# A change to a kernel

A Trainium2 kernel in Tile. Each change is traced through the code before it is run; then its result is given, and at the end why.

## The inputs

From the reference program:

~~~python
D_MODEL = 1024
BATCH = 1
SEQ = 2048
DEPTH = 1
DEC_BATCH = 8
DEC_SEQ = 16
PAST_LEN = 1024
CHUNK = 64
Q_BLOCK = 128
D_MIX = D_MODEL
SB_WIDTH = D_MIX // 2
SB_HEAD_DIM = 64
SB_HEADS = SB_WIDTH // SB_HEAD_DIM
HG_WIDTH = D_MIX - SB_WIDTH
HG_HEAD_DIM = 128
HG_HEADS = HG_WIDTH // HG_HEAD_DIM
SPLIT_WIDTHS = [SB_WIDTH] * 4 + [HG_WIDTH] * 4
D_IN = sum(SPLIT_WIDTHS)
DEEPNORM_ALPHA = (2 * DEPTH) ** 0.25
DEEPNORM_BETA = (8 * DEPTH) ** -0.25
LN_EPS = 1e-5
RMS_EPS = 1e-6
kernel_name = "stickbreak_hgrn2_deepnorm_stream_step"
_first_inputs = setup_inputs
_narrow_inputs = setup_inputs
~~~

The reference program's inputs, by name, type and shape:

~~~text
x_prompt: float32 [1, 2048, 1024]
x_sample: float32 [8, 16, 1024]
cache_k: float32 [1, 8, 8, 1024, 64]
cache_v: float32 [1, 8, 8, 1024, 64]
state_s: float32 [1, 8, 4, 128, 128]
w_in: float32 [1, 1024, 4096]
w_out: float32 [1, 1024, 1024]
lb_logits: float32 [2, 512]
hgrn_norm_g: float32 [1, 512]
ln_g: float32 [1, 1024]
ln_b: float32 [1, 1024]
~~~

## The kernel

This version passes the check below. Parts that the changes do not touch are left out, as marked.

~~~python
from contextlib import ExitStack
import numpy as np
import concourse.bass as bass
import concourse.tile as tile
from concourse import mybir
from concourse._compat import with_exitstack
F32 = mybir.dt.float32
F32R = mybir.dt.float32r
U8 = mybir.dt.uint8
AF = mybir.ActivationFunctionType
ALU = mybir.AluOpType
PSUM = bass.MemoryType.PSUM
DRAM = bass.MemoryType.DRAM
P = 128
DM = 1024
KT = DM // P
T = 2048
NB, TS = 8, 16
PAST = 1024
H, DH = 8, 64
HG, DG = 4, 128
ALPHA = 2.0 ** 0.25
LN_EPS = 1e-5
RMS_EPS = 1e-6
LEVELS = (1, 2, 4, 8, 16, 32, 64)
BLK = 32
EB = 2
PRE = 2
NL = LEVELS.index(BLK)
TW = 384
TX = T + P
CW = 512
PASSES = ((0, 4), (4, 6), (6, 8))
HRATE = 1.0
SRATE = 0.95
CRATE = 2
ORATE = 0.9
QA, KA, VA, GA, QH, FH, IH, GH = (512 * i for i in range(8))
def constants():
    i = np.arange(P)
    s, t = i[:, None], i[None, :]
    x = s ^ t
    lev = np.stack([(s < t) & (x >= m) & (x < 2 * m) for m in LEVELS[:NL]] + [s == t], 1)
    f = lambda a: np.ascontiguousarray(a, dtype=np.float32)
    c = {
        "ident": f(s == t),
        "ntri": f(np.where(t < s, 0.0, -2.0 ** 66)),
        "levels": f(lev),
        "tri16": f(np.arange(TS)[None, :] < (i % TS)[:, None]),
        "hmask": f((i // TS)[:, None] == np.arange(H)[None, :]),
    }
    return c
@with_exitstack
def stream_step_kernel(ctx: ExitStack, tc: tile.TileContext, x_prompt, x_sample, cache_k, cache_v, state_s,
                       w_in, w_out, lb_logits, hgrn_norm_g, ln_g, ln_b,
                       ident_d, ntri_d, levels_d, tri16_d, hmask_d,
                       y_prompt, y_sample, k_prompt, v_prompt, s_prompt, k_sample, v_sample, s_sample):
    nc = tc.nc
    ctx.enter_context(tc.manual_schedule())
    mm, act, dve, pool, dma = nc.tensor.matmul, nc.scalar, nc.vector, nc.gpsimd, nc.sync
    ALLOC = lambda name, bufs=1, **k: tc.tile_pool(name=name, bufs=bufs, **({} if "space" in k and k["space"] == DRAM
                                                                             else {"reuse_waits": "tile"}), **k)
    f32 = lambda ap: ap.bitcast(F32)
    cst = ctx.enter_context(ALLOC("cst"))
    scr = ctx.enter_context(ALLOC("scr", space=DRAM))
    ident = cst.tile([P, P], F32, name="ident")
    dma.dma_start(ident, ident_d)
    identr = cst.tile([P, P], F32R, name="identr")
    ntri = cst.tile([P, P], F32R, name="ntri")
    ones = cst.tile([P, P], F32R, name="ones")
    pool.memset(f32(ones), 1.0)
    lev = cst.tile([P, NL + 1, P], U8, name="lev")
    hmask = cst.tile([P, H], F32, name="hmask")
    qT_d = scr.tile([4, 2, P, TX], F32, name="qT_d")
    kT_d = scr.tile([4, 2, P, TX], F32, name="kT_d")
    gT_d = scr.tile([4, P, TX], F32, name="gT_d")
    ks_d = scr.tile([P, 512], F32, name="ks_d")
    vs_d = scr.tile([P, 512], F32, name="vs_d")
    v_d = scr.tile([TX, H, P], F32, name="v_d")
    mx_d = [scr.tile([P, TX], F32, name=f"mx_d{e}") for e in range(KT)]
    nhalf = cst.tile([P, 4], F32, name="nhalf")
    pool.memset(nhalf, -0.5)
    vecs = cst.tile([P, 12], F32, name="vecs")
    lb = cst.tile([P, HG], F32, name="lb")
    oml = cst.tile([P, HG], F32, name="oml")
    ng = vecs[:, 8:12]
    def copy(eng, dst, src):
        if eng is act:
            act.copy(dst, src)
        elif eng is pool:
            pool.tensor_scalar(dst, src, 1.0, None, ALU.mult)
        else:
            eng.tensor_copy(dst, src)
    def split(eng_hi, eng_lo, hi, lo, src):
        copy(eng_hi, hi, src)
        eng_lo.tensor_tensor(lo, src, f32(hi), ALU.subtract)
    late = []
    def defer(fn, n=2):
        late.append([n, fn])
    def tick():
        for d in late:
            d[0] -= 1
        while late and late[0][0] <= 0:
            late.pop(0)[1]()
    def rsqrt(dst, src, scale, eps):
        pool.tensor_scalar(dst, src, scale, eps, ALU.mult, ALU.add)
        pool.tensor_tensor(dst, dst, nhalf[:, :dst.shape[1]], ALU.pow)
    def bc(ap, n):
        return ap.unsqueeze(2).to_broadcast([ap.shape[0], ap.shape[1], n])
    LZ = 3
    LS = 2
    SB = 2 * LZ + 2
    PB = 4
    GO = 1
    jobs = [(h, g0, g1) for g0, g1 in PASSES for h in range(H)]
    units = []
    first = {}
    for job, (h, g0, g1) in enumerate(jobs):
        first[job] = len(units)
        for G in range(g0, g1):
            first.setdefault((h, G // 2), len(units))
            nk = (2 * G + 2) * P
            for lo in range((nk - 1) // CW * CW, -1, -CW):
                units.append((job, G, lo, min(lo + CW, nk), lo + CW >= nk, lo == 0))
    NU = len(units)
    NS = 90
    HOLD = 1
    MG = 1
    SH0 = pool
    SH1 = dve
    KE = pool
    WE = dve
    SE = dve
    Ks, Vs, Qs, Gs, Os, U = {}, {}, {}, {}, {}, {}
    todo = {}
    later, later2, later3 = [], [], []
    def at(step, fn):
        todo.setdefault(max(step, -LZ - 9), []).append(fn)
    def load_k(job, i):
        h, g0, g1 = jobs[job]
        c = (g1 - 1) // 4 - i
        if c < 0:
            return
        if i == 0:
            Ks[job] = (wn if job == 0 else stk).tile([P, T], F32R, name="kst", tag="kst" if job else "wh")
        p, o = h // 2, (h % 2) * DH
        cs = slice(c * 1024, min((c + 1) * 1024, g1 * 256))
        for r in range(2):
            dma.dma_start(f32(Ks[job])[r * DH:(r + 1) * DH, cs], kT_d[p][r, o:o + DH, cs])
    def load_v(job, i):
        h, g0, g1 = jobs[job]
        c = (g1 - 1) // 4 - i
        if c < 0:
            return
        if i == 0:
            Vs[job] = stk.tile([P, 16, P], F32R, name="vst", tag="vst")
        b0, b1 = c * 8, min((c + 1) * 8, g1 * 2)
        dma.dma_start(f32(Vs[job])[:, b0:b1], v_d[b0 * P:b1 * P, h, :].rearrange("(b p) c -> p b c", p=P))
    def load_q(h, g):
        p, o = h // 2, (h % 2) * DH
        if h == g == 0:
            Qs["pre"] = wn.tile([P, 2, 2, 512], F32R, name="qr", tag="wl")
        q = Qs["pre"][:, g] if h == 0 and g < 2 else qk.tile([P, 2, 512], F32R, name="qr", tag="qr")
        cs = slice(g * 512, (g + 1) * 512)
        for r in range(2):
            dma.dma_start(f32(q)[r * DH:(r + 1) * DH], qT_d[p][:, o:o + DH, cs].rearrange("a d t -> d a t"))
        Qs[(h, g)] = q
    hg_ctx, wn_ctx = ExitStack(), ExitStack()
    wn = wn_ctx.enter_context(ALLOC("wn", side="right"))
    with ExitStack() as ph:
        E = lambda *a, **k: ph.enter_context(ALLOC(*a, **k))
        R = lambda *a, **k: hg_ctx.enter_context(ALLOC(*a, side="right", **k))
        hp = R("hp", 2)
        hw = R("hw", 2)
        stp = R("stp")
        xt = E("xt")
        wp = E("wp", 2)
        xr = E("xr", 2)
        ev = E("ev", 2)
        st = [[stp.tile([P, P], F32, name=f"st{h}_{j}") for j in range(2)] for h in range(HG)]
        pp = E("pp", 2, space=PSUM)
        pt = R("pt", 2, space=PSUM)
        psc = R("psc", 2, space=PSUM)
        pho = R("pho", 2, space=PSUM)
        x_s = x_sample.rearrange("b t d -> (b t) d")
        TILES = {0: [(0, 384), (384, 384), (768, 384)], 1: [(0, 384), (384, 384), (768, 256)]}
        def tok0(half, t):
            return T if half == 0 and t >= 1024 else half * 1024 + t
        def spans(half, t0, n):
            if half == 0 and t0 + n > 1024:
                return [(0, t0, 1024 - t0), (1024 - t0, T, t0 + n - 1024)]
            return [(0, half * 1024 + t0, n)]
        A = [(KA, 0), (QA, 0), (VA, 0), (GA, 0), (VA, 2), (KA, 1), (QA, 1), (GA, 1),
             (KA, 2), (QA, 2), (GA, 2), (KA, 3), (QA, 3), (GA, 3)]
        order = []
        for half in range(2):
            a = list(A)
            take = [3, 3, 2, 6]
            for h in range(HG):
                if h % 2 == 0:
                    order.append((half, IH, h))
                order += [(half, sec, h) for sec in (FH, QH, GH)]
                order += [(half, *a.pop(0)) for _ in range(take[h])]
        wide = lambda sec: sec in (VA, IH)
        loads = []
        for i, (half, sec, j) in enumerate(order):
            for c in range(2 if wide(sec) else 1):
                loads.append((i, c))
        raws = {}
        nload = [0]
        def load_raw(upto):
            while nload[0] < len(loads) and nload[0] < upto:
                i, c = loads[nload[0]]
                half, sec, j = order[i]
                c0 = sec + j * P
                if wide(sec):
                    r = wp.tile([P, 4, 2 * P], F32, name="wr", tag="wr")
                    dma.dma_start(r, w_in[0][c * 512:(c + 1) * 512, c0:c0 + 2 * P].rearrange("(k p) c -> p k c", p=P))
                else:
                    r = wp.tile([P, KT, P], F32, name="wr", tag="wr")
                    dma.dma_start(r, w_in[0][:, c0:c0 + P].rearrange("(k p) c -> p k c", p=P))
                raws[(i, c)] = r
                nload[0] += 1
        wts = {}
        first_load = {}
        for n_, (i, c) in enumerate(loads):
            first_load.setdefault(i, n_)
        def split_w(i):
            if i >= len(order):
                return
            w = wide(order[i][1])
            m = 2 if w else 1
            hi = (wn if w else wp).tile([P, KT, m * P], F32R, name="wh", tag="wh", bufs=1 if w else 2)
            lo = (wn if w else wp).tile([P, KT, m * P], F32R, name="wl", tag="wl", bufs=1 if w else 2)
            for c in range(m):
# ... lines 236 to 238 left out
                for e in range(2):
                    ks, kr = slice(4 * c + n * e, 4 * c + n * e + n), slice(n * e, n * e + n)
                    split(act, dve if i == 0 and e else pool, hi[:, ks], lo[:, ks], r[:, kr])
            wts[i] = hi, lo
        xT = {}
        xraw = {}
        def load_x(half, b):
            if b >= (9 if half == 0 else 8) or (half, b) in xraw:
                return
            r = xr.tile([P, DM], F32, name=f"x{half}_{b}", tag="x")
            t = tok0(half, b * P)
            dma.dma_start(r, x_s if t == T else x_prompt[0, t:t + P, :])
            xraw[(half, b)] = r
        def prep_x(half, i):
            t0, n = TILES[half][i]
            xh = xt.tile([P, KT, TW], F32R, name="xh", tag=f"xh{i}")
            xl = xt.tile([P, KT, TW], F32R, name="xl", tag=f"xl{i}")
            xT[i] = xh, xl
            for b in range(t0 // P, (t0 + n) // P):
# ... lines 258 to 260 left out
                for k4 in range(2):
                    ps = pt.tile([P, 4, P], F32, name="xT", tag="pt")
                    for k in range(4):
                        c = (k4 * 4 + k) * P
                        nc.tensor.transpose(ps[:, k], r[:, c:c + P], ident)
                    o = b * P - t0
                    dst = lambda z: z[:, k4 * 4:k4 * 4 + 4, o:o + P]
                    split(act, dve, dst(xh), dst(xl), ps)
                    yield
        def pe_T(i, o, n, w):
            (wh, wl), (xh, xl) = w, xT[i]
            for k in range(KT):
                mm(o, wh[:, k], xh[:, k, :n], start=k == 0, stop=False)
                mm(o, wh[:, k], xl[:, k, :n], start=False, stop=False)
                mm(o, wl[:, k], xh[:, k, :n], start=False, stop=k == KT - 1)
                if k in (2, 5):
                    yield
        def pe_N(i, o, b, w):
            (wh, wl), (xh, xl) = w, xT[i]
            ts = slice(b * P, (b + 1) * P)
            for k in range(KT):
                mm(o, xh[:, k, ts], wh[:, k], start=k == 0, stop=False)
                mm(o, xh[:, k, ts], wl[:, k], start=False, stop=False)
                mm(o, xl[:, k, ts], wh[:, k], start=False, stop=k == KT - 1)
                if k == 3:
                    yield
        def silu_to(dst, o, n, scalar=None):
            sg = ev.tile([P, TW], F32, name="sg", tag="sg", bufs=1)
            act.activation(sg[:, :n], o, AF.Sigmoid)
            if scalar is None:
                dve.tensor_tensor(dst, o, sg[:, :n], ALU.mult)
            else:
                dve.scalar_tensor_tensor(dst, o, scalar, sg[:, :n], ALU.mult, ALU.mult)
        def evac_T(half, sec, j, i, o, n, hg):
            t0 = TILES[half][i][0]
            if sec == FH:
                f = hg["f"][:, t0:t0 + n]
                act.activation(f, o, AF.Sigmoid)
                dve.tensor_scalar(f, f, oml[:, j:j + 1], lb[:, j:j + 1], ALU.mult, ALU.add)
            elif sec == QH:
# ... lines 301 to 303 left out
            else:
                e = ev.tile([P, TW], F32, name="ev", tag="ev")
# ... lines 306 to 308 left out
                else:
                    e2 = ev.tile([P, 2, TW], F32R, name="e2", tag="e2", bufs=EB)
                    eh, el = e2[:, 0], e2[:, 1]
                    split(act, dve, eh[:, :n], el[:, :n], o)
                    d = (qT_d if sec == QA else kT_d)[j]
                    out = [(d[0], f32(eh)), (d[1], f32(el))]
                    if sec == KA:
                        act.copy(e[:, :n], o)
                for a, c, m in spans(half, t0, n):
                    for d, r in out:
# ... lines 319 to 321 left out
        def k_natural(half, j, t0, n, e):
            nb = n // P
            ps = pt.tile([P, 4, P], F32, name="kn", tag="pt")
            for b in range(nb):
                nc.tensor.transpose(ps[:, b], e[:, b * P:(b + 1) * P], ident)
            kn = ev.tile([P, 3, P], F32, name="kn", tag="kn")
            act.copy(kn[:, :nb], ps[:, :nb])
            defer(lambda: k_store(half, j, t0, n, kn))
        def k_store(half, j, t0, n, kn):
            for a, c, m in spans(half, t0, n):
                b0, bn = a // P, m // P
                if c == T:
                    dma.dma_start(ks_d[:, j * P:(j + 1) * P], kn[:, b0])
                    continue
                for hh in range(2):
                    dma.dma_start(k_prompt[0, 0, 2 * j + hh, c:c + m].rearrange("(b p) d -> p b d", p=P),
                                  kn[:, b0:b0 + bn, hh * DH:(hh + 1) * DH])
        def evac_N(half, sec, j, i, b, o, hg):
# ... lines 340 to 344 left out
            vt = ev.tile([P, 256], F32, name="vt", tag="kn")
            vs = ev.tile([P, 4, 2, DH], F32R, name="vs", tag="e2", bufs=EB)
            o4 = o.rearrange("t (h d) -> t h d", d=DH)
            if tok0(half, t) < T:
                split(act, dve, vs[:, :, 0], vs[:, :, 1], o4)
            act.copy(vt, o)
            defer(lambda: v_store(j, tok0(half, t), vt, vs))
        def v_store(j, r0, vt, vs):
            if r0 < T:
                dma.dma_start(v_d[r0:r0 + P, 2 * j:2 * j + 4], f32(vs).rearrange("t h a d -> t h (a d)"))
            v3 = vt.rearrange("t (h d) -> t h d", d=DH)
            if r0 == T:
                dma.dma_start(vs_d[:, j * P:j * P + 256], vt)
            if r0 < T:
                dma.dma_start(v_prompt[0, 0, 2 * j:2 * j + 4, r0:r0 + P].rearrange("h t d -> t h d"), v3)
        def hgrn(half, h, hg, t0, nch):
            n = nch * P
            smp = half == 0 and t0 + n > 1024
            npr = nch - 1 if smp else nch
            c0 = t0 // P
            q, f, g = (hg[a][:, t0:t0 + n] for a in "qfg")
            iv = lambda c: hg["i"][:, c0 + c]
            ch = lambda a, c: a[:, c * P:(c + 1) * P]
            if smp:
                s0 = xr.tile([P, NB, P], F32, name="s0", tag="x")
                dma.dma_start(s0, state_s[0, :, h].rearrange("b d e -> d b e"))
            kS = hw.tile([P, TW], F32, name="kS", tag="kS")[:, :n]
            dve.tensor_scalar(kS, f, -1.0, 1.0, ALU.mult, ALU.add)
            sc = hw.tile([P, 3, P], F32, name="sc", tag="sc")
            dp = hw.tile([P, TW], F32, name="dp", tag="kN")[:, :n]
            dh = hw.tile([P, TW], F32R, name="dh", tag="dh")[:, :n]
            dl = hw.tile([P, TW], F32R, name="dl", tag="dl")[:, :n]
# ... lines 377 to 380 left out
            def scores(k):
                ps = psc.tile([P, 4, P], F32, name="ps", tag="ps")
                for c in range(k):
                    mm(ps[:, c], ch(kS, c), ch(q, c), start=True, stop=True)
                return ps[:, :k]
            tot = f
            tot16 = None
            for li, m in enumerate(LEVELS):
                k = nch if m < TS else npr
                if m < BLK:
                    ps = scores(k)
                    dve.copy_predicated(sc[:, :k], lev[:, li:li + 1].to_broadcast([P, k, P]), ps)
                else:
                    ps = psc.tile([P, 4, P], F32, name="ps", tag="ps")
                    for s0_ in range(0, P, 2 * m):
                        for c in range(k):
                            mm(ps[s0_:s0_ + m, c, :m], kS[:, c * P + s0_:c * P + s0_ + m],
                               q[:, c * P + s0_ + m:c * P + s0_ + 2 * m], start=True, stop=True)
                    for s0_ in range(0, P, 2 * m):
                        dve.tensor_copy(sc[s0_:s0_ + m, :k, s0_ + m:s0_ + 2 * m], ps[s0_:s0_ + m, :k, :m])
                nn = k * P
                q4 = q[:, :nn].rearrange("p (b two m) -> p b two m", two=2, m=m)
                k4 = kS[:, :nn].rearrange("p (b two m) -> p b two m", two=2, m=m)
                t3 = tot[:, :nn // m].rearrange("p (b two) -> p b two", two=2)
                dve.tensor_tensor(q4[:, :, 1], q4[:, :, 1], bc(t3[:, :, 0], m), ALU.mult)
                dve.tensor_tensor(k4[:, :, 0], k4[:, :, 0], bc(t3[:, :, 1], m), ALU.mult)
                nt = hw.tile([P, TW // 2 // m], F32, name=f"tot{m}", tag=f"tot{m}")[:, :nn // (2 * m)]
                dve.tensor_tensor(nt, t3[:, :, 0], t3[:, :, 1], ALU.mult)
                tot = nt
                if m == 8:
                    tot16 = nt
                if m == 2:
                    copy(act, dh, dp)
                if m == 4:
                    pool.tensor_tensor(dl, dp, f32(dh), ALU.subtract)
                yield
            ps = psc.tile([P, 4, P], F32, name="ps", tag="ps")[:, :nch]
            mm(ps, ones, dh, start=True, stop=False)
            mm(ps, ones, dl, start=False, stop=True)
            dve.copy_predicated(sc[:, :nch], lev[:, NL:NL + 1].to_broadcast([P, nch, P]), ps)
            pk = pt.tile([P, 4, P], F32, name="pk", tag="pt")
            for c in range(nch):
                nc.tensor.transpose(pk[:, c], ch(kS, c), ident)
            kN = hw.tile([P, 3, P], F32, name="kN", tag="kN")
            act.copy(kN[:, :nch], pk[:, :nch])
            if smp:
                qz = xr.tile([P, NB, P], F32, name="qz", tag="x")
                pool.memset(qz, 0.0)
                for b in range(NB):
                    pool.tensor_copy(qz[:, b, b * TS:(b + 1) * TS], ch(q, npr)[:, b * TS:(b + 1) * TS])
            yield
            po = pho.tile([P, 4, P], F32, name="po", tag="po")
            pu = pt.tile([P, 4, P], F32, name="pu", tag="pt")
            for c in range(npr):
                mm(pu[:, c], kN[:, c], iv(c), start=True, stop=True)
            olds = []
            tmp = hw.tile([P, 2, P], F32, name="stt", tag="stt")
            cur = st[h][(c0 // 3 + half) % 2]
            for c in range(npr):
                olds.append(cur)
                new = tmp[:, c] if c < npr - 1 else st[h][(c0 // 3 + half + 1) % 2]
                if half == 0 and c0 + c == 0:
                    dve.tensor_copy(new, pu[:, c])
                else:
                    dve.scalar_tensor_tensor(new, cur, tot[:, c:c + 1], pu[:, c], ALU.mult, ALU.add)
                cur = new
            yield
            for c in range(npr):
                only = half == 0 and c0 + c == 0
                mm(po[:, c], sc[:, c], iv(c), start=True, stop=only)
                if not only:
                    mm(po[:, c], ch(q, c), olds[c], start=False, stop=True)
            if smp:
                c = npr
                mm(po[:, c], sc[:, c], iv(c), start=True, stop=False)
                for b in range(NB):
                    mm(po[:, c], qz[:, b], s0[:, b], start=False, stop=b == NB - 1)
            ms = hw.tile([P, 4], F32, name="ms", tag="ms")
            sq = hw.tile([P, P], F32, name="sq", tag="sq", bufs=1)
            for c in range(nch):
                act.activation(sq, po[:, c], AF.Square, accum_out=ms[:, c:c + 1])
            yield
            rs = hw.tile([P, 4], F32, name="rs", tag="rs")
            rsqrt(rs[:, :nch], ms[:, :nch], 1.0 / DG, RMS_EPS)
            yield
            on = hw.tile([P, 3, P], F32, name="on", tag="on", bufs=1)
            dve.tensor_tensor(on[:, :nch], po[:, :nch], bc(rs[:, :nch], P), ALU.mult)
            yield
            pq = pt.tile([P, 4, P], F32, name="pq", tag="pt")
            for c in range(nch):
                nc.tensor.transpose(pq[:, c], on[:, c], ident)
            mo = hw.tile([P, 3, P], F32, name="mo", tag="mo")
            dve.tensor_tensor(mo[:, :nch], pq[:, :nch], g.rearrange("p (c t) -> p c t", t=P), ALU.mult)
            mf = mo.rearrange("p c t -> p (c t)")
            for a, c, m in spans(half, t0, n):
                defer(lambda a=a, c=c, m=m: dma.dma_start(mx_d[4 + h][:, c:c + m], mf[:, a:a + m]), 2)
            if half == 1 and t0 + n == 1024:
                dma.dma_start(s_prompt[0, 0, h], st[h][(c0 // 3 + half + 1) % 2])
            if smp:
                yield
                iz = qz
                pool.tensor_tensor(iz, iv(npr).unsqueeze(1).to_broadcast([P, NB, P]), bc(hmask, P), ALU.mult)
                yield
                for b in range(NB):
                    if b % 4 == 0:
                        pb = psc.tile([P, 4, P], F32, name="pb", tag="ps")
                        mm(pb, kN[:, npr], iz[:, b:b + 4], start=True, stop=True)
                    o = npr * P // TS + b
                    dve.scalar_tensor_tensor(s0[:, b], s0[:, b], tot16[:, o:o + 1], pb[:, b % 4], ALU.mult, ALU.add)
                defer(lambda: dma.dma_start(s_sample[0, :, h].rearrange("b d e -> d b e"), s0), 2)
        def small():
            levf = xr.tile([P, NB, P], F32, name="levf", tag="x")[:, :NL + 1]
            dma.dma_start(levf, levels_d)
            dma.dma_start(hmask, hmask_d)
            vraw = cst.tile([12, P], F32, name="vraw")
            dma.dma_start(vraw[0:8, :], lb_logits.rearrange("r (h p) -> (r h) p", p=P))
            dma.dma_start(vraw[8:12, :], hgrn_norm_g[0].rearrange("(h p) -> h p", p=P))
            nt_raw = xr.tile([P, P], F32, name="nt_raw", tag="x")
            dma.dma_start(nt_raw, ntri_d)
            pool.tensor_copy(lev, levf)
            copy(pool, identr, ident)
            copy(pool, ntri, nt_raw)
            pv = pt.tile([P, 512], F32, name="pv", tag="pt")
            nc.tensor.transpose(pv[:, :12], vraw, ident[:12, :12])
            dve.tensor_copy(vecs, pv[:, :12])
            mx = cst.tile([P, HG], F32, name="lbmx")
            ee = cst.tile([P, 2, HG], F32, name="lbe")
            den = cst.tile([P, HG], F32, name="lbd")
            dve.tensor_tensor(mx, vecs[:, 0:4], vecs[:, 4:8], ALU.max)
            for r in range(2):
                dve.tensor_tensor(ee[:, r], vecs[:, 4 * r:4 * r + 4], mx, ALU.subtract)
            act.activation(ee, ee, AF.Exp)
            dve.tensor_tensor(den, ee[:, 0], ee[:, 1], ALU.add)
            dve.reciprocal(den, den)
            dve.tensor_tensor(lb, ee[:, 0], den, ALU.mult)
            dve.tensor_scalar(oml, lb, -1.0, 1.0, ALU.mult, ALU.add)
        chains = []
        credit = [0.0]
        def step_chain():
            if not chains:
                return False
            g = chains.pop(0)
            done = next(g[1], 0) == 0
            if not done:
                chains.insert(min(1, len(chains)), g)
            return True
        RATE = HRATE
        prep = []
        def run_prep(n):
            while prep and n:
                if next(prep[0], 0) == 0:
                    prep.pop(0)
                else:
                    n -= 1
        def weave(rate):
            tick()
            run_prep(1)
            credit[0] = min(credit[0] + rate, 2.0)
            while credit[0] >= 1.0 and step_chain():
                credit[0] -= 1.0
        def drain(upto):
            while any(c[0] <= upto for c in chains):
                step_chain()
                tick()
        def gen1(g):
            for _ in g:
                yield 1
        load_x(0, 0)
        load_raw(2)
        load_x(0, 1)
        pend = []
        prep.extend(gen1(prep_x(0, i)) for i in range(3))
        run_prep(2)
        split_w(0)
        run_prep(PRE)
        hgs = {}
        ihs = {}
        for i, (half, sec, j) in enumerate(order):
            hg = None
            if sec == IH:
                drain(4 * half + j - 2)
                for c in range(2):
                    ihs[j + c] = hp.tile([P, 9, P], F32, name="hi", tag="hi", bufs=3)
                hg = [ihs[j], ihs[j + 1]]
            elif sec in (FH, QH, GH):
                if sec == FH:
                    drain(4 * half + j - 2)
                    hgs[j] = {a: hp.tile([P, 3 * TW], F32, name=f"h{a}", tag=f"h{a}") for a in "qfg"}
# ... lines 569 to 573 left out
                load_k(0, 0)
                load_q(0, 0)
                load_q(0, 1)
            if last:
                drain(4 * half + 3)
                load_x(1, 0)
                load_x(1, 1)
            for ti, (t0, n) in enumerate(TILES[half]):
                if wide(sec):
                    for b in range(n // P):
                        ps = pp.tile([P, 512], F32, name="pj", tag="pj")
                        o = ps[:, :256]
                        for _ in pe_N(ti, o, b, w):
                            weave(RATE)
                        evac_N(half, sec, j, ti, b, o, hg)
                        weave(RATE)
                else:
                    ps = pp.tile([P, 512], F32, name="pj", tag="pj")
                    o = ps[:, :n]
                    for _ in pe_T(ti, o, n, w):
                        weave(RATE)
                    for a in pend:
                        k_natural(*a)
                    pend = []
                    kn = evac_T(half, sec, j, ti, o, n, hg)
                    if kn:
                        pend.append(kn)
                    weave(RATE)
                if ti == (i == 0):
                    split_w(i + 1)
                elif ti == 1 and i + 2 < len(order):
                    load_raw(first_load[i + 2] + 2)
                if last:
                    prep.append(gen1(prep_x(1, ti)))
            if i == 0:
                small()
            if sec == GH:
                for t0, n in TILES[half]:
                    chains.append((4 * half + j, gen1(hgrn(half, j, hg, t0, n // P))))
        for a in pend:
            k_natural(*a)
        for _ in range(4):
            tick()
    with ExitStack() as ph:
        E = lambda *a, **k: ph.enter_context(ALLOC(*a, **k))
        stk = E("stk", 2)
        qk = E("qk", 2)
        row = E("row", 2)
        fix = E("fix")
        wtp = E("wtp", 4)
        pz = E("pz", 2, space=PSUM)
        smp_ctx = ExitStack()
        skr = smp_ctx.enter_context(ALLOC("skr"))
        tri16 = fix.tile([P, TS], F32, name="tri16")
        dma.dma_start(tri16, tri16_d)
        NK = 4
        keeps = [fix.tile([P, CW + 1], F32, name=f"keep{i}") for i in range(NK)]
        for t in keeps:
            pool.memset(t[:, CW:CW + 1], 1.0)
        SC = DH ** -0.5
        cnt = [0]
        def new_keep(ks):
            cnt[0] += 1
            return ks[cnt[0] % len(ks)]
        def scan(kp, wd, carry, pr):
            kr = kp[:, CW - wd:CW + 1][:, ::-1]
            dve.tensor_tensor_scan(pr[:, CW - wd:CW + 1][:, ::-1], kr, kr, carry, ALU.mult, ALU.bypass)
        def load_g(h, g):
            gt = qk.tile([P, 512], F32, name="gt", tag="gt", bufs=3)
            for r in range(2):
                dma.dma_start(gt[r * DH:(r + 1) * DH],
                              gT_d[h // 2][(h % 2) * DH:(h % 2 + 1) * DH, g * 512:(g + 1) * 512])
            Gs[(h, g)] = gt
        for job, (h, g0, g1) in enumerate(jobs):
            n0 = first[job] - LZ
            for i in range(2):
                if job:
                    at(n0 - 5 + 2 * i, lambda j=job, i=i: load_k(j, i))
                at(n0 + i if job else -99, lambda j=job, i=i: load_v(j, i))
            for g in range(g0 // 2, g1 // 2):
                n1 = first[(h, g)] - LZ
                if job:
                    at(n1 - 4, lambda h=h, g=g: load_q(h, g))
                at(n1 + GO if job else -99, lambda h=h, g=g: load_g(h, g))
        def width(u, j):
            job, G, lo, hi, top, bot = units[u]
            h = jobs[job][0]
            return min(hi, (2 * G + j + 1) * P) - lo
        def z_part(u, j):
            if u >= NU:
                return
            job, G, lo, hi, top, bot = units[u]
            h = jobs[job][0]
            wd = width(u, j)
            z = pz.tile([P, CW], F32, name="z", tag="pz")
            q0 = (G % 2) * 256 + j * P
            q, k = Qs[(h, G // 2)], Ks[job]
            mm(z[:, :wd], q[:, 0, q0:q0 + P], k[:, lo:lo + wd], start=True, stop=False)
            mm(z[:, :wd], q[:, 1, q0:q0 + P], k[:, lo:lo + wd], start=False, stop=not top)
            if top:
                mm(z[:, wd - P:wd], identr, ntri, start=False, stop=True)
            s = row.tile([P, CW], F32, name="s", tag="s", bufs=SB)
            act.activation(s[:, :wd], z[:, :wd], AF.Sigmoid, scale=SC)
            kp = new_keep(keeps)
            if j == 0 or u >= NS:
                act.activation(kp[:, CW - wd:CW], z[:, :wd], AF.Sigmoid, scale=-SC)
            else:
                later.append(lambda: KE.tensor_scalar(kp[:, CW - wd:CW], s[:, :wd], -1.0, 1.0, ALU.mult, ALU.add))
            U[(u, j)] = [s, kp]
        def s_part(u, j):
            if u >= NU or u < 0:
                return
            job, G, lo, hi, top, bot = units[u]
            h = jobs[job][0]
            wd = width(u, j)
            s, kp = U[(u, j)]
            pr = row.tile([P, CW + 1], F32, name="pr", tag="pr", bufs=PB)
            scan(kp, wd, 1.0 if top else U[(u - 1, j)][1], pr)
            pool.tensor_tensor(s[:, :wd], s[:, :wd], pr[:, CW - wd + 1:CW + 1], ALU.mult)
            U[(u, j)] = [s, pr[:, CW - wd:CW - wd + 1]]
        pend_c = []
        hold = [0]
        def t_part(u, i):
# ... lines 697 to 704 left out
            pt_ = pw.tile([P, 512], F32, name="wt", tag="pw")
            th = wtp.tile([P, 512], F32R, name="wh", tag="wh")
            tl = wtp.tile([P, 512], F32R, name="wl", tag="wl")
            cols = [(0, 0), (0, 1), (1, 1)] if diag else [(0, 0), (0, 1), (1, 0), (1, 1)]
            for x, (ii, j) in enumerate(cols):
                c = (kb + ii) * P - lo
                nc.tensor.transpose(pt_[:, x * P:(x + 1) * P], U[(u, j)][0][:, c:c + P], ident)
            nw = len(cols) * P
            copy(act, th[:, :nw], pt_[:, :nw])
            later.append(lambda: dve.tensor_tensor(tl[:, :nw], pt_[:, :nw], f32(th[:, :nw]), ALU.subtract))
            def c_part():
                if diag:
                    Os[(h, G)] = pa.tile([P, 512], F32, name="po", tag="po")
                o = Os[(h, G)][:, :256]
                v = Vs[job]
                for ii in range(2):
                    q = slice(P if diag and ii == 1 else 0, 256)
                    x = slice(256 * ii, 256 * ii + q.stop - q.start)
                    mm(o[:, q], v[:, kb + ii], th[:, x], start=diag and ii == 0, stop=False)
                    mm(o[:, q], v[:, kb + ii], tl[:, x], start=False, stop=kb == 0 and ii == 1)
                if kb == 0:
                    return (h, G)
            pend_c.append(c_part)
        def flush_c():
            r = pend_c.pop(0)() if pend_c else None
            if r:
                finish(*r)
                hold[0] = HOLD
        def finish(h, G):
            po = Os.pop((h, G))
            gt = Gs[(h, G // 2)]
            g0 = (G % 2) * 256
            mg = qk.tile([P, 256], F32, name="mg", tag="mg")
            gate = lambda: dve.tensor_tensor(mg, po[:, :256], gt[:, g0:g0 + 256], ALU.mult)
            t1 = qk.tile([DH, 256], F32, name="t1", tag="t1")
            mo = qk.tile([DH, 256], F32, name="mo", tag="mo", bufs=3)
            if MG:
                later.append(gate)
                later2.append(lambda: act.copy(t1, mg[DH:P]))
                later3.append(lambda: pool.tensor_tensor(mo, mg[0:DH], t1, ALU.add))
            else:
                gate()
                later.append(lambda: act.copy(t1, mg[DH:P]))
                later2.append(lambda: pool.tensor_tensor(mo, mg[0:DH], t1, ALU.add))
            r = (h % 2) * DH
            def store():
                dma.dma_start(mx_d[h // 2][r:r + DH, G * 256:(G + 1) * 256], mo)
                done.add((h, G))
            defer(store, 4 + MG)
        def sample_init():
            for r, (q, k) in enumerate(((qsh, ksh), (qsl, ksl))):
                dma.dma_start(f32(q), qT_d[:, r, :, T:].rearrange("a p t -> p a t"))
                dma.dma_start(f32(k), kT_d[:, r, :, T:].rearrange("a p t -> p a t"))
            dma.dma_start(vs, vs_d)
            dma.dma_start(gs, gT_d[:, :, T:].rearrange("a p t -> p a t"))
            for t in qbd:
                pool.memset(f32(t), 0.0)
            yield
        kraws, vraws = {}, {}
        def load_ks(b, c):
            if b >= NB:
                return
            t = skr.tile([P, 4, H, DH], F32, name="kr", tag="kr", bufs=2)
            dma.dma_start(t, cache_k[0, b, :, c * CW:(c + 1) * CW].rearrange("h (p j) d -> p j h d", j=4))
            kraws[(b, c)] = t
        def load_vs(b, c, jh):
            t = sk.tile([P, H, 2, DH], F32, name="vr", tag="vr", bufs=2)
            dma.dma_start(t, cache_v[0, b, :, c * CW:(c + 1) * CW].rearrange(
                "h (p j) d -> p h j d", j=4)[:, :, 2 * jh:2 * jh + 2])
            vraws[(b, c, jh)] = t
        rows = {}
        Q = lambda t, p: t[:, p * P:(p + 1) * P]
        def sample_k(b, c):
            qh_, ql_ = qbd
            cs = slice(b * TS, (b + 1) * TS)
            if c == 1:
                blk = lambda t, a: t[a * DH:(a + 1) * DH, a * TS:a * TS + 640].rearrange(
                    "p (x y) -> p x y", y=160)[:, :, :TS]
                for a in range(2):
                    copy(act, blk(qh_, a), qsh[a * DH:(a + 1) * DH, :, cs])
                    copy(dve, blk(ql_, a), qsl[a * DH:(a + 1) * DH, :, cs])
                sn = sk.tile([P, P], F32, name="sn", tag="sn")
                pool.memset(sn, 0.0)
            load_ks(*((b, 0) if c == 1 else (b + 1, 1)))
            kr = kraws.pop((b, c))
            def z_add(p, kh, kl):
                mm(zs, Q(qh_, p), kh, start=p == 0, stop=False)
                mm(zs, Q(qh_, p), kl, start=False, stop=False)
                mm(zs, Q(ql_, p), kh, start=False, stop=p == 3)
            ks_ = []
            for p in range(4):
                pk = px.tile([P, 4, P], F32, name="pk", tag="px")
                for j in range(4):
                    nc.tensor.transpose(pk[:, j], kr[:, j, 2 * p:2 * p + 2].rearrange("p h d -> p (h d)"), ident)
                kh = sk.tile([P, 4, P], F32R, name="kh", tag="kh", bufs=4)
                kl = sk.tile([P, 4, P], F32R, name="kl", tag="kl", bufs=4)
                act.copy(kh, pk)
                later.append(lambda pk=pk, kh=kh, kl=kl: dve.tensor_tensor(kl, pk, f32(kh), ALU.subtract))
                ks_.append((p, kh, kl))
                yield
            yield
            zs = px.tile([P, 4, P], F32, name="zs", tag="px")
# ... lines 807 to 810 left out
            s = sk.tile([P, CW], F32, name="ss", tag="ss", bufs=2)
            act.activation(s.rearrange("q (p j) -> q p j", j=4), zs.rearrange("q j p -> q p j"),
                           AF.Sigmoid, scale=SC)
            rows[(b, c)] = s
            yield
            if c == 1:
                zn = px.tile([P, 512], F32, name="zn", tag="px")[:, :TS]
                for p in range(4):
                    mm(zn, Q(qh_, p), ksh[:, p, cs], start=p == 0, stop=False)
                    mm(zn, Q(qh_, p), ksl[:, p, cs], start=False, stop=False)
                    mm(zn, Q(ql_, p), ksh[:, p, cs], start=False, stop=p == 3)
                act.activation(sn[:, cs], zn, AF.Sigmoid, scale=SC)
                pool.tensor_tensor(sn[:, cs], sn[:, cs], tri16, ALU.mult)
                rows[b] = sn
            yield
        def row_keep(s, wd, name):
            kp = skeeps[name]
            SE.tensor_scalar(kp[:, CW - wd:CW], s, -1.0, 1.0, ALU.mult, ALU.add)
            return kp
        def row_scan(kp, wd, carry):
            pr = sk.tile([P, CW + 1], F32, name="spr", tag="spr", bufs=2)
            scan(kp, wd, carry, pr)
            return pr
        def w_t(w, nj):
            pt_ = px.tile([P, 4, P], F32, name="swt", tag="px")
            for j in range(nj):
                nc.tensor.transpose(pt_[:, j], w[:, j], ident)
            wt_ = sk.tile([P, 4, P], F32, name="swT", tag="swT", bufs=2)
            copy(act, wt_[:, :nj], pt_[:, :nj])
            return wt_
        so = {}
        def sample_r(b, c):
# ... lines 843 to 849 left out
            if c == 1:
                pn = row_scan(kn, P, 1.0)
                rows["carry"] = pn[:, CW - P:CW - P + 1]
                wn = sk.tile([P, 1, P], F32, name="swn", tag="swn")
# ... lines 854 to 859 left out
            w = sk.tile([P, 4, P], F32, name="sw", tag="sw", bufs=2)
# ... lines 861 to 864 left out
        def sample_v(b, c):
# ... lines 866 to 871 left out
            if c == 1:
                so[b] = ps1.tile([P, 512], F32, name="so", tag="so")
# ... lines 874 to 883 left out
        def sample_o(b):
            om = sk.tile([P, 4, P], F32, name="om", tag="om")
            act.copy(om, so.pop(b).rearrange("q (p c) -> q p c", c=P))
            yield
            yield
            pse = px.tile([P, 4, P], F32, name="pse", tag="px")
            for p in range(4):
                nc.tensor.transpose(pse[:, p], om[:, p], ident)
            def gate():
                for a in range(2):
                    for p in range(4):
                        r, q = slice(a * DH, (a + 1) * DH), (2 * p + a) * TS
                        dve.tensor_tensor(ms_[r, p, b * TS:(b + 1) * TS], pse[r, p, q:q + TS],
                                          gs[r, p, b * TS:(b + 1) * TS], ALU.mult)
# ... lines 898 to 919 left out
        def run_later():
            now = later[:]
            later[:], later2[:], later3[:] = later2[:], later3[:], []
            for fn in now:
                fn()
# ... lines 925 to 948 left out
        def last_chains():
            while step_chain():
                yield
# ... lines 952 to 955 left out
        for _ in range(4):
# ... lines 957 to 963 left out
        qsh = sk.tile([P, 4, P], F32R, name="qsh")
        qsl = sk.tile([P, 4, P], F32R, name="qsl")
        gs = sk.tile([P, 4, P], F32, name="gs")
        ksh = sk.tile([P, 4, P], F32R, name="ksh")
        ksl = sk.tile([P, 4, P], F32R, name="ksl")
        vs = sk.tile([P, 512], F32, name="vs")
        ms_ = sk.tile([P, 4, P], F32, name="ms_")
        skeeps = [sk.tile([P, CW + 1], F32, name="skp0"), sk.tile([P, CW + 1], F32, name="skp1")]
        for t in skeeps:
            pool.memset(t[:, CW:], 1.0)
        QW = 4 * 160 + 32
        qbd = [sk.tile([P, QW], F32R, name=f"qbd{i}") for i in range(2)]
        at(first[1], wn_ctx.close)
        def new_rows(h):
            for src, dst in ((ks_d, k_sample), (vs_d, v_sample)):
                dma.dma_start(dst[0, :, h], src[:, h * DH:(h + 1) * DH].rearrange("(b t) d -> b t d", t=TS))
# ... lines 980 to 984 left out
        for _ in guest:
# ... lines 986 to 991 left out
        woh = wo.tile([P, KT, DM], F32R, name="woh")
        wol = wo.tile([P, KT, DM], F32R, name="wol")
        lng = wo.tile([P, DM], F32, name="lng")
        lnb = wo.tile([P, DM], F32, name="lnb")
        xs_f = x_sample.rearrange("b t d -> (b t) d")
        ysf = y_sample.rearrange("b t d -> (b t) d")
        L = {}
        def load_wo():
            for e in range(KT):
                r = io.tile([P, DM], F32, name="wor", tag="xr", bufs=3)
                dma.dma_start(r, w_out[0, e * P:(e + 1) * P, :])
                yield
                split(act, dve if e % 2 else pool, woh[:, e], wol[:, e], r)
                yield
            dma.dma_start(lng, ln_g.to_broadcast([P, DM]))
            dma.dma_start(lnb, ln_b.to_broadcast([P, DM]))
        BLKS = [16] + list(range(16))
        def ready(k):
            return BLKS[k] == 16 or all((h, BLKS[k] // 2) in done for h in range(H))
        def out_load(k):
            if k >= len(BLKS) or k in L or not ready(k):
                return
            blk = BLKS[k]
            ms = []
            for hf in range(2):
                m = pools[0].tile([P, 4, P], F32, name="mt", tag=f"mt{hf}")
                for e in range(4):
                    dma.dma_start(m[:, e], mx_d[4 * hf + e][:, blk * P:(blk + 1) * P])
                ms.append(m)
            L[k] = {"m": ms}
        def out_x(k):
            if k not in L or "x" in L[k]:
                return
            blk = BLKS[k]
            x = pools[1].tile([P, DM], F32, name="xr", tag="xr", bufs=3)
            dma.dma_start(x, xs_f if blk == 16 else x_prompt[0, blk * P:(blk + 1) * P, :])
            L[k]["x"] = x
        def out_split(k, hf):
            if k not in L or hf in L[k]:
                return
            mh = pools[0].tile([P, 4, P], F32R, name="mh", tag=f"mh{hf}")
            ml = pools[0].tile([P, 4, P], F32R, name="ml", tag=f"ml{hf}")
            split(act, pool, mh, ml, L[k]["m"][hf])
            L[k][hf] = mh, ml
        def out_proj():
            yield from load_wo()
            for k, blk in enumerate(BLKS):
# ... lines 1039 to 1052 left out
                bs = io.tile([P, 2, 6], F32, name="bs", tag="bs")
                for c in range(2):
                    cs = slice(c * 512, (c + 1) * 512)
                    ps = px.tile([P, 512], F32, name="py", tag="px")
# ... lines 1057 to 1077 left out
        def run_tail():
            if tails:
                tails.pop(0)()
        def add_x(x, bs, c, cs, ps):
            dve.scalar_tensor_tensor(x[:, cs], x[:, cs], ALPHA, ps, ALU.mult, ALU.add)
            dve.bn_stats(bs[:, c], x[:, cs])
        def norm(blk, x, bs):
            mv = io.tile([P, 2], F32, name="mv", tag="mv")
            rd = io.tile([P, 1], F32, name="rd", tag="rd")
            def stats():
                dve.bn_aggr(mv, bs)
                rsqrt(rd, mv[:, 1:2], 1.0, LN_EPS)
            def center(cs, eng):
                if eng is dve:
                    dve.scalar_tensor_tensor(x[:, cs], x[:, cs], mv[:, 0:1], lng[:, cs], ALU.subtract, ALU.mult)
                else:
                    dve.tensor_scalar(x[:, cs], x[:, cs], mv[:, 0:1], rd, ALU.subtract, ALU.mult)
                    pool.tensor_tensor(x[:, cs], x[:, cs], lng[:, cs], ALU.mult)
            def shift(cs, eng):
                if eng is dve:
                    dve.scalar_tensor_tensor(x[:, cs], x[:, cs], rd, lnb[:, cs], ALU.mult, ALU.add)
                else:
                    pool.tensor_tensor(x[:, cs], x[:, cs], lnb[:, cs], ALU.add)
            def store(cs):
                dma.dma_start(ysf[:, cs] if blk == 16 else y_prompt[0, blk * P:(blk + 1) * P, cs], x[:, cs])
# ... lines 1103 to 1106 left out
            def both():
                shift(h0, SH0)
                shift(h1, SH1)
# ... lines 1110 to 1120 left out
        for _ in range(4):
            tick()
        for _ in guest:
            run_later()
_INS = ["x_prompt", "x_sample", "cache_k", "cache_v", "state_s", "w_in", "w_out", "lb_logits", "hgrn_norm_g",
        "ln_g", "ln_b"]
_OUTS = [(1, T, DM), (NB, TS, DM), (1, 1, H, T, DH), (1, 1, H, T, DH), (1, 1, HG, DG, DG),
         (1, NB, H, TS, DH), (1, NB, H, TS, DH), (1, NB, HG, DG, DG)]
def kernel(**inputs):
    import concourse.bacc as bacc
# ... lines 1131 to 1133 left out
    for name, a in [(n, np.ascontiguousarray(inputs[n])) for n in _INS] + list(constants().items()):
        arrays[f"in_{name}"] = a
        args.append(nc.dram_tensor(f"in_{name}", a.shape, mybir.dt.from_np(a.dtype), kind="ExternalInput").ap())
    for i, shape in enumerate(_OUTS):
        args.append(nc.dram_tensor(f"out_{i}", shape, F32, kind="ExternalOutput").ap())
# ... lines 1139 to 1143 left out
~~~

## The check

Each version is built for the chip and then run in the instruction-level simulator with its race detector on. The run must end, and the outputs must be finite and agree with the reference within bounds. A version can fail by a data race, a semaphore race, a deadlock, NaN or inf, wrong values, a read of memory that it has not written, or a refusal by the build. The simulator fills memory that was never written with NaN and refuses most reads of bytes that still belong to an earlier tile. Tile gives a tile its slot at its first write; tiles of one tag take their slots in the order in which the code first writes them, while other ready work may be reordered; a deadlock over slots is found when the kernel is built. The race detector takes semaphore waits and drains, with what follows from them, as order. Queue order serves between TensorE's matmuls and transposes, except in the row-tile case below; on another engine it does not order a compute instruction's write after an earlier compute instruction's read, whatever the distance. It also counts as data races, when nothing orders them, two engines on one PSUM bank and 32-partition quadrant, reads included; two matmuls from different row tiles of one tiling mode into one bank and quadrant; and two Pool instructions in which different Q7 cores both read or both write the same 16 partitions, the cores being counted from each operand's start partition. A wait on an engine's compute instruction covers its earlier compute instructions. Most reads of SBUF or PSUM bytes last written under another tensor's name are refused, padding included.

## Change 1, to the kernel above

~~~diff
--- before.py
+++ after.py
@@ -65,8 +65,6 @@
     scr = ctx.enter_context(ALLOC("scr", space=DRAM))
     ident = cst.tile([P, P], F32, name="ident")
     dma.dma_start(ident, ident_d)
-    identr = cst.tile([P, P], F32R, name="identr")
-    ntri = cst.tile([P, P], F32R, name="ntri")
     ones = cst.tile([P, P], F32R, name="ones")
     pool.memset(f32(ones), 1.0)
     lev = cst.tile([P, NL + 1, P], U8, name="lev")
@@ -177,7 +175,7 @@
         wp = E("wp", 2)
         xr = E("xr", 2)
         ev = E("ev", 2)
-        st = [[stp.tile([P, P], F32, name=f"st{h}_{j}") for j in range(2)] for h in range(HG)]
+        st = [[stp.tile([P, P], F32, name=f"st{h}_{j}") for j in range(3)] for h in range(HG)]
         pp = E("pp", 2, space=PSUM)
         pt = R("pt", 2, space=PSUM)
         psc = R("psc", 2, space=PSUM)
@@ -435,10 +433,10 @@
                 mm(pu[:, c], kN[:, c], iv(c), start=True, stop=True)
             olds = []
             tmp = hw.tile([P, 2, P], F32, name="stt", tag="stt")
-            cur = st[h][(c0 // 3 + half) % 2]
+            cur = st[h][(c0 // 3 + 3 * half) % 3]
             for c in range(npr):
                 olds.append(cur)
-                new = tmp[:, c] if c < npr - 1 else st[h][(c0 // 3 + half + 1) % 2]
+                new = tmp[:, c] if c < npr - 1 else st[h][(c0 // 3 + 3 * half + 1) % 3]
                 if half == 0 and c0 + c == 0:
                     dve.tensor_copy(new, pu[:, c])
                 else:
@@ -456,9 +454,9 @@
                 for b in range(NB):
                     mm(po[:, c], qz[:, b], s0[:, b], start=False, stop=b == NB - 1)
             ms = hw.tile([P, 4], F32, name="ms", tag="ms")
-            sq = hw.tile([P, P], F32, name="sq", tag="sq", bufs=1)
+            mo = hw.tile([P, 3, P], F32, name="mo", tag="mo")
             for c in range(nch):
-                act.activation(sq, po[:, c], AF.Square, accum_out=ms[:, c:c + 1])
+                act.activation(mo[:, c], po[:, c], AF.Square, accum_out=ms[:, c:c + 1])
             yield
             rs = hw.tile([P, 4], F32, name="rs", tag="rs")
             rsqrt(rs[:, :nch], ms[:, :nch], 1.0 / DG, RMS_EPS)
@@ -469,13 +467,12 @@
             pq = pt.tile([P, 4, P], F32, name="pq", tag="pt")
             for c in range(nch):
                 nc.tensor.transpose(pq[:, c], on[:, c], ident)
-            mo = hw.tile([P, 3, P], F32, name="mo", tag="mo")
             dve.tensor_tensor(mo[:, :nch], pq[:, :nch], g.rearrange("p (c t) -> p c t", t=P), ALU.mult)
             mf = mo.rearrange("p c t -> p (c t)")
             for a, c, m in spans(half, t0, n):
                 defer(lambda a=a, c=c, m=m: dma.dma_start(mx_d[4 + h][:, c:c + m], mf[:, a:a + m]), 2)
             if half == 1 and t0 + n == 1024:
-                dma.dma_start(s_prompt[0, 0, h], st[h][(c0 // 3 + half + 1) % 2])
+                dma.dma_start(s_prompt[0, 0, h], st[h][(c0 // 3 + 3 * half + 1) % 3])
             if smp:
                 yield
                 iz = qz
@@ -492,14 +489,10 @@
             levf = xr.tile([P, NB, P], F32, name="levf", tag="x")[:, :NL + 1]
             dma.dma_start(levf, levels_d)
             dma.dma_start(hmask, hmask_d)
-            vraw = cst.tile([12, P], F32, name="vraw")
+            vraw = xr.tile([12, P], F32, name="vraw", tag="x")
             dma.dma_start(vraw[0:8, :], lb_logits.rearrange("r (h p) -> (r h) p", p=P))
             dma.dma_start(vraw[8:12, :], hgrn_norm_g[0].rearrange("(h p) -> h p", p=P))
-            nt_raw = xr.tile([P, P], F32, name="nt_raw", tag="x")
-            dma.dma_start(nt_raw, ntri_d)
             pool.tensor_copy(lev, levf)
-            copy(pool, identr, ident)
-            copy(pool, ntri, nt_raw)
             pv = pt.tile([P, 512], F32, name="pv", tag="pt")
             nc.tensor.transpose(pv[:, :12], vraw, ident[:12, :12])
             dve.tensor_copy(vecs, pv[:, :12])
@@ -626,10 +619,15 @@
         skr = smp_ctx.enter_context(ALLOC("skr"))
         tri16 = fix.tile([P, TS], F32, name="tri16")
         dma.dma_start(tri16, tri16_d)
+        identr = fix.tile([P, P], F32R, name="identr")
+        ntri = fix.tile([P, P], F32R, name="ntri")
+        copy(pool, identr, ident)
         NK = 4
         keeps = [fix.tile([P, CW + 1], F32, name=f"keep{i}") for i in range(NK)]
         for t in keeps:
             pool.memset(t[:, CW:CW + 1], 1.0)
+        dma.dma_start(keeps[0][:, :P], ntri_d)
+        copy(pool, ntri, keeps[0][:, :P])
         SC = DH ** -0.5
         cnt = [0]
         def new_keep(ks):
~~~

### Trace

1. Hunks in diff order.
 a. `cst` loses `identr` and `ntri` (512 B each per partition).
 b. `st` becomes three tiles per head in `stp` (8 to 12 tiles).
 c. Read and write indices go from modulo 2 to modulo 3, with `3 * half`.
 d. `sq` goes; the Square activation writes `mo[:, c]`, so `mo` (pool `hw`, 2 slots) is first written by ScalarE, earlier.
 e. The later `mo = hw.tile` goes, and the `s_prompt` index changes.
 f. `vraw` moves from `cst` to `xr`, tag "x"; `nt_raw` and the two copies leave `small()`.
 g. `identr` and `ntri` are made in `fix`; `ntri_d` is loaded through `keeps[0][:, :P]`.

2. State rotation by hand. The tiles start at chunks c0 = 0, 3, 6, so `c0 // 3` = 0, 1, 2. Half 0 reads 0, 1, 2 and writes 1, 2, 0. Half 1 adds 3: it reads 0, 1, 2 and writes 1, 2, 0. The hand-over between halves is index 0, written by half 0's last tile. There npr is 2, so c = 0 goes to `tmp` and c = 1 to `st[h][0]`. The last tile of half 1 has c0 = 6 and t0 + n = 1024; `s_prompt` reads (2+3+1)%3 = 0, the tile just written. `st[h][0]` is unwritten at the first tile, but `only` skips its matmul and `tensor_copy` skips `cur`. The values agree.

3. Can a state be overwritten in code order before the output matmul, one yield later, reads `olds[0]`? `step_chain` pops the front and reinserts at position 1, so two chains alternate. Tile t reads index t; the writer of that index is tile t+2, which starts only after tile t has ended. Three buffers leave more room than two.

4. `mo` as Square scratch. Its shape [P, 3, P] takes nch of at most 3, and the output is fp32 SBUF, legal on ScalarE. Then `dve.tensor_tensor(mo[:, :nch], pq...)` overwrites every column that the store sends. Is the write-after-write ordered? Tile tracks it on `mo`. Independently, the data path also runs ACT, `ms`, `rs` on Pool, `on` on VectorE, the transpose, then the VectorE write. A wait on the last Square's result covers the earlier ones.

5. Can holding `mo` longer give a slot deadlock? There are two slots and at most two chains in flight, A and B. C's first `mo` write needs A's store to have finished, which is safe if that store is emitted before it. A's store is deferred two ticks from its last part. C starts after A ends and runs seven level steps plus the score/transposition and state steps before Square, alternating with its partner. `weave` ticks once and steps at most twice; `drain` ticks with every step. The store is therefore queued well before C's Square in phase 1. For the chains that run on into phase 2, `last_chains` yields once per step, but `run_steps` and its ticks are left out. About ten steps of slack per chain remain there, against a two-tick delay that a five-tick store ahead in `late` could lengthen. No printed line gives a cycle.

6. `vraw` under tag "x". The tiles in `small()` were `levf`, `nt_raw`; they become `levf`, `vraw`, the same count in code order. `small()` runs after all of i = 0, when all three x tiles have been projected. `levf` is released by `pool.tensor_copy(lev, levf)`, and `vraw` by the transpose, which reads exactly [12, P]. Rows 0-7 and 8-11 are both DMA-written under the name `vraw`. Later "x" tiles (`s0`, `load_x(1, ...)`) come after the transpose is emitted. This closes.

7. `identr` and `ntri`: who reads them? The printed reader is `mm(z[:, wd - P:wd], identr, ntri, ...)` in `z_part`, after the new block. Phase 1 transposes use `ident`. No printed line of phase 1 names either; parts of `hgrn` and `prep_x` are left out. Both are still written as F32R by Pool `tensor_scalar`, SBUF to SBUF, all from partition 0, so Q7 cores do not cross.

8. Staging in `keeps[0]`. The memsets touch column 512; the DMA writes columns 0..127 and the Pool copy reads those same 128. The Pool copy must wait for the DMA: Tile emits that through the tile's access history, and the DMA page of the Trainium skill gives the full increment as the sign of landed data. The first keep row into `keeps[0]` is Pool's own `KE.tensor_scalar`, a write-after-read against the Pool copy, on the same engine, and is the same tile's history. `new_keep` increments first, so use begins at `keeps[1]`. `scan` reads columns CW-wd..CW, all rewritten before it, so mask values do not leak.

9. The DMA is the second writer of a tile whose slot came with the memset. Does it wait for the phase-1 owner of those bytes? `reuse_waits: "tile"` is set on the pool and Tile owns slot synchronisation. Those waits concern phase-1 instructions already emitted, and no printed line closes a loop from them through the sync queue.

10. Space in phase 1: +2048 (`st`) -1024 -512 (`vraw`) -512 (`sq`) = 0. At the start of phase 2 the `hg` pools are still open as far as shown, so the sum is needed, in bytes per partition.
 - `cst`: 512+512+768+288 = 2080.
 - `wn`: 16384. `hp`: 13824+27648 = 41472.
 - `hw`: 2*11872+1536 = 25280. `stp`: 6144.
 - `stk`: 32768. `qk`: 21504. `row`: 16384+8320 = 24704.
 - `fix`: 64+8320+1024 = 9408. `wtp`: 16384. `skr`: 16384.

 The total is 212512. The SBUF page of the Trainium skill gives about 208 KiB usable, about 212,800, so about 300 B remain. The kernel before has 211488 by the same sum, so growth is 1024 B. It fits, narrowly; small tiles in left-out lines could change this. Once the `hg` pools close, the change is -512 B.

11. Weighing. Rotation, scratch reuse, staging and the moved constants all close. The riskiest new access is the DMA into `keeps[0][:, :P]`, closed by `copy(pool, ntri, keeps[0][:, :P])` preceding, on the same tile, any sigmoid into it. The remaining risks are the margin of about 300 B and the unseen phase-2 ticks. The forecast is that the version passes.

Verdict before the run: it passes the check (chance of passing: 82 in 100).

### Result

The version passed the check.

## Why change 1 passed

A near version deadlocked:

~~~text
DeadlockException: Deadlock detected!
Tile on_1349 (needed by I-1350, InstActivation from kernel.py::459) is waiting for a slot of tag 'on' (without tag= or offset=, a tile's tag is its name) of pool 'hw' (bufs=1); all of that tag's slots are held by on_1323.
Tile pj_1415 (needed by I-1416, InstMatmult from kernel.py::280) is waiting for a slot of tag 'pj' (without tag= or offset=, a tile's tag is its name) of pool 'pp' (bufs=2); all of that tag's slots are held by pj_1327, pj_1373.
If the tiles on a line above must be live at the same time, raise bufs= for their tag or give some of them another tag.
  line 1136, in kernel: with tile.TileContext(nc) as tc:
~~~

From that version to this one:

~~~diff
--- before.py
+++ after.py
@@ -455,11 +455,12 @@
                     mm(po[:, c], qz[:, b], s0[:, b], start=False, stop=b == NB - 1)
             ms = hw.tile([P, 4], F32, name="ms", tag="ms")
-            on = hw.tile([P, 3, P], F32, name="on", tag="on", bufs=1)
+            mo = hw.tile([P, 3, P], F32, name="mo", tag="mo")
             for c in range(nch):
-                act.activation(on[:, c], po[:, c], AF.Square, accum_out=ms[:, c:c + 1])
+                act.activation(mo[:, c], po[:, c], AF.Square, accum_out=ms[:, c:c + 1])
             yield
             rs = hw.tile([P, 4], F32, name="rs", tag="rs")
             rsqrt(rs[:, :nch], ms[:, :nch], 1.0 / DG, RMS_EPS)
             yield
+            on = hw.tile([P, 3, P], F32, name="on", tag="on", bufs=1)
             dve.tensor_tensor(on[:, :nch], po[:, :nch], bc(rs[:, :nch], P), ALU.mult)
             yield
@@ -467,5 +468,4 @@
             for c in range(nch):
                 nc.tensor.transpose(pq[:, c], on[:, c], ident)
-            mo = hw.tile([P, 3, P], F32, name="mo", tag="mo")
             dve.tensor_tensor(mo[:, :nch], pq[:, :nch], g.rearrange("p (c t) -> p c t", t=P), ALU.mult)
             mf = mo.rearrange("p c t -> p (c t)")
@@ -622,10 +622,11 @@
         identr = fix.tile([P, P], F32R, name="identr")
         ntri = fix.tile([P, P], F32R, name="ntri")
-        dma.dma_start(f32(identr), ident_d)
-        dma.dma_start(f32(ntri), ntri_d)
+        copy(pool, identr, ident)
         NK = 4
         keeps = [fix.tile([P, CW + 1], F32, name=f"keep{i}") for i in range(NK)]
         for t in keeps:
             pool.memset(t[:, CW:CW + 1], 1.0)
+        dma.dma_start(keeps[0][:, :P], ntri_d)
+        copy(pool, ntri, keeps[0][:, :P])
         SC = DH ** -0.5
         cnt = [0]
~~~

The easiest place to break was the scratch that replaced `sq`. The near version wrote the squares into `on`, a tag with `bufs=1`. Its slot was then taken at the Square and freed only after `nc.tensor.transpose(pq[:, c], on[:, c], ident)`, three yields later.

`step_chain` alternates two chains, so the second reached its Square inside that span. The message shows `on_1349`, needed by I-1350 (InstActivation), waiting for `on_1323`. It also shows `pj_1415` waiting for `pj_1327` and `pj_1373`. Likely the projection evacuations stood behind I-1350 on ScalarE, while the first chain's transposes stood behind I-1416 on TensorE, closing the cycle. The message names both waits, not those queue positions.

The version that passed squares into `mo`, whose tag has the pool's two slots, one for each running chain. `on` is first written by `dve.tensor_tensor(on[:, :nch], ...)`, one yield before its transposes, as in the passing kernel; there `sq` was a separate scratch that only the Squares used. A third chain needs an earlier `mo` store, deferred two ticks, before its own Square.

The rule is the stated one that a tile takes its slot at its first write and that slot deadlocks are found at build. The near version also filled `identr` and `ntri` by DMA; its message says nothing about that.

On a chip. No chip run of this version is shown, and a pass in the simulator leaves that open.

The trace in hindsight. Step 5 decided it: two `mo` slots for two chains. The trace never examined the one-slot `on`, and step 11 put the greatest risk in `keeps[0]`, which the near version's message does not mention.

False: step 8, "all rewritten before it": `scan` also reads column 512, which keeps its memset 1.0; only CW-wd to 511 are rewritten. Step 5, "from its last part": the sample chain defers its `mo` store two yields before its end.

The byte sums in step 10 recount correctly, to 212512. The pass settles that the margin of about 300 B held at build and that step 5's unseen phase-2 ticks made no deadlock. Steps 5 and 10 leaned on left-out lines, and step 9 partly on a guess.

To carry over. When scratch output is redirected into an existing tile, count the slots of its tag against the chains that interleave, from the new first write to the last read, and check what each engine queues in between.
